# A change to a kernel

A Trainium2 kernel in raw Bass. Each change is traced through the code before it is run; then its result is given, and at the end why.

## The inputs

From the reference program:

~~~python
D_MODEL = 1024
BATCH = 1
SEQ = 256
DEPTH = 1
NSA_HEADS = 8
NSA_KV_GROUPS = 2
NSA_HPG = NSA_HEADS // NSA_KV_GROUPS
NSA_HEAD_DIM = 64
CMP_LEN = 32
CMP_STRIDE = 16
CMP_HIDDEN = 256
SEL_BLOCK = 64
SEL_TOP_N = 16
N_LOCAL_SEL = 2
WINDOW = 512
Q_BLOCK = 128
RET_HEADS = 4
RET_QK_DIM = 128
RET_V_DIM = 256
RET_CHUNK = 128
ROPE_BASE = 10000.0
REL_BUCKETS = 32
REL_MAX_DIST = 128
N_GROUPS = 4
EXPERTS_PER_GROUP = 8
N_EXPERTS = N_GROUPS * EXPERTS_PER_GROUP
EXPERT_TOP_K = 2
EXPERT_FF = 256
EPS = 1e-6
NSA_Q_W = NSA_HEADS * NSA_HEAD_DIM
NSA_KV_W = NSA_KV_GROUPS * NSA_HEAD_DIM
RET_QK_W = RET_HEADS * RET_QK_DIM
RET_V_W = RET_HEADS * RET_V_DIM
SPLITS = (NSA_Q_W, 6 * NSA_KV_W, 3 * NSA_HEADS, RET_QK_W, RET_QK_W, RET_V_W, RET_V_W, D_MODEL, D_MODEL)
IN_PROJ_W = NSA_Q_W + 6 * NSA_KV_W + 3 * NSA_HEADS + 2 * RET_QK_W + 2 * RET_V_W + 2 * D_MODEL
kernel_name = 'hybrid_nsa_retention_hmoe_block'
_drawn_inputs = setup_inputs
def setup_inputs(seed: int = 0) -> dict:
    key = jax.random.key(seed)
    ks = jax.random.split(key, 24)
    f32 = jnp.float32
    def nrm(k, shape, scale):
        return jax.random.normal(k, shape, f32) * scale
    D = D_MODEL
    return {
        'x': nrm(ks[0], (BATCH, SEQ, D), 1.0),
        'rel_bias': nrm(ks[1], (REL_BUCKETS, NSA_HEADS), 0.5),
        'norm_mix': 1.0 + nrm(ks[2], (DEPTH, D), 0.01),
        'w_in': nrm(ks[3], (DEPTH, D, IN_PROJ_W), D ** -0.5),
        'cmp_pos_k': nrm(ks[4], (DEPTH, CMP_LEN, NSA_HEAD_DIM), 0.1),
        'cmp_k_w1': nrm(ks[5], (DEPTH, CMP_LEN * NSA_HEAD_DIM, CMP_HIDDEN), (CMP_LEN * NSA_HEAD_DIM) ** -0.5),
        'cmp_k_w2': nrm(ks[6], (DEPTH, CMP_HIDDEN, NSA_HEAD_DIM), CMP_HIDDEN ** -0.5),
        'cmp_pos_v': nrm(ks[7], (DEPTH, CMP_LEN, NSA_HEAD_DIM), 0.1),
        'cmp_v_w1': nrm(ks[8], (DEPTH, CMP_LEN * NSA_HEAD_DIM, CMP_HIDDEN), (CMP_LEN * NSA_HEAD_DIM) ** -0.5),
        'cmp_v_w2': nrm(ks[9], (DEPTH, CMP_HIDDEN, NSA_HEAD_DIM), CMP_HIDDEN ** -0.5),
        'ret_norm': 1.0 + nrm(ks[10], (DEPTH, RET_V_W), 0.01),
        'w_nsa_up': nrm(ks[11], (DEPTH, NSA_Q_W, D), NSA_Q_W ** -0.5),
        'w_ret_up': nrm(ks[12], (DEPTH, RET_V_W, D), RET_V_W ** -0.5),
        'w_out': nrm(ks[13], (DEPTH, D, D), D ** -0.5),
        'norm_ffn': 1.0 + nrm(ks[14], (DEPTH, D), 0.01),
        'w_router_group': nrm(ks[15], (DEPTH, D, N_GROUPS), D ** -0.5),
        'b_router_group': nrm(ks[16], (DEPTH, N_GROUPS), 0.01),
        'w_router_expert': nrm(ks[17], (DEPTH, D, N_EXPERTS), D ** -0.5),
        'b_router_expert': nrm(ks[18], (DEPTH, N_EXPERTS), 0.01),
        'moe_w_gate': nrm(ks[19], (DEPTH, N_EXPERTS, D, EXPERT_FF), D ** -0.5),
        'moe_w_up': nrm(ks[20], (DEPTH, N_EXPERTS, D, EXPERT_FF), D ** -0.5),
        'moe_w_down': nrm(ks[21], (DEPTH, N_EXPERTS, EXPERT_FF, D), EXPERT_FF ** -0.5),
        'norm_final': 1.0 + nrm(ks[22], (D,), 0.01),
    }
def setup_inputs(seed=0):
    import zlib
    import numpy as np
    out = dict(_drawn_inputs(seed))
    spreads = {}
    factors = {'norm_mix': 3.205,
     'cmp_pos_k': 23.311,
     'ret_norm': 37.26,
     'b_router_group': 40.152,
     'b_router_expert': 32.336,
     'norm_final': 180.055,
     'cmp_pos_v': 63.527,
     'norm_ffn': 8.0}
    for name, (base, spread) in spreads.items():
        noise = np.random.default_rng([zlib.crc32(name.encode()), seed]).standard_normal(out[name].shape)
        drawn = base * np.exp(spread * noise) if base else spread * noise
        out[name] = jnp.asarray(drawn.astype(out[name].dtype))
    for name, factor in factors.items():
        out[name] = (out[name] * factor).astype(out[name].dtype)
    return out
~~~

## The kernel

This version passes the check below. Parts that the changes do not touch are left out, as marked.

~~~python
from contextlib import ExitStack
import numpy as np
import concourse.bass as bass
from concourse import mybir
F32 = mybir.dt.float32
U32 = mybir.dt.uint32
ALU = mybir.AluOpType
ACT = mybir.ActivationFunctionType
AX = mybir.AxisListType.X
P = 128
D, S = 1024, 256
KT = D // P
TT = S // P
HEADS, GROUPS, HD = 8, 2, 64
PAIRS = HEADS // 2
CMP_LEN, CMP_STRIDE, CMP_HID = 32, 16, 256
# ... lines 17 to 19 left out
RH, RQ, RV = 4, 128, 256
NG, EPG, NE, FF = 4, 8, 32, 256
EPS = 1e-6
C = 32
# ... lines 24 to 27 left out
NVEC = 3 * KT + CMP_LEN
NEG = -1e30
COLS = dict(q=0, kv=512, ga=1280, qr=1304, kr=1816, vr=2328, gr=3352, gate_a=4376, gate_r=5400)
SLOT = KT * 512
NSLOT = 4
PARTS0 = 4
def t5_bucket(dist):
    dist = np.maximum(dist, 0)
    exact = BUCKETS // 2
    d = np.maximum(dist, 1).astype(np.float32)
    large = exact + (np.log(d / np.float32(exact)) / np.float32(np.log(MAX_DIST / exact))
                     * np.float32(BUCKETS - exact)).astype(np.int32)
    return np.where(dist < exact, dist, np.minimum(large, BUCKETS - 1))
def shape_tables():
    def onehot(dist):
        t = np.zeros((BUCKETS + 1, dist.size), np.float32)
        t[t5_bucket(dist), np.arange(dist.size)] = 1.0
        t[BUCKETS] = np.where(dist < 0, np.float32(NEG), 0)
        return t
    buckets = onehot(S - 1 - np.arange(S + P))
    ident = np.eye(P, dtype=np.float32)
    pos = np.arange(S, dtype=np.float32)
    half = RQ // 2
    inv = (np.float32(10000.0) ** (-np.arange(half, dtype=np.float32) / np.float32(half))).astype(np.float32)
    ang = (pos[:, None] * inv[None, :]).astype(np.float32)
    cos, sin = np.cos(ang).astype(np.float32), np.sin(ang).astype(np.float32)
    rot = np.stack([np.concatenate([cos, cos], 1), np.concatenate([-sin, sin], 1)], 1)
    rot = rot.reshape(TT, P, 2, RQ).transpose(1, 0, 2, 3).reshape(P, -1)
    logg = np.log(1.0 - 2.0 ** (-5.0 - np.arange(RH)))
    diff = np.arange(S)[None, :] - np.arange(P)[:, None]
    dec = np.where(diff[None] >= 0, np.exp(np.maximum(diff, 0)[None] * logg[:, None, None]), 0) * RQ ** -0.5
    dec = dec.transpose(1, 0, 2).astype(np.float32).reshape(P, -1)
    t = np.arange(S)
    mc = (t[:, None] - (np.arange(NC16) * CMP_STRIDE + CMP_LEN - 1)[None, :] >= 0).astype(np.float32)
    mc = mc.reshape(TT, P, NC16).transpose(1, 0, 2).reshape(P, -1)
    hm = (np.arange(P)[:, None] // NC16 == np.arange(HEADS)[None, :]).astype(np.float32)
# ... lines 64 to 73 stand in the diff
C_DEC = C_ROT + TT * 2 * RQ
C_TRI = C_DEC + RH * S
C_FOLD = C_TRI + P
C_END = C_FOLD + C
BLOCKS = ["qr", "kv0", "kv1", "q", "kr", "w1k", "vr0", "w1v", "vr1", "gr0", "gr1",
          "ga0", "ga1", "gb0", "gb1", "upn", "upr0", "upr1", "out0"]
JOBS = (["qr0", "R", "qr1", "btab"]
        + ["kvcT", "ksT", "vs", "kwT", "vwg", "qT0", "qT1"]
        + ["S0.0", "S0.1", "S1.0", "S1.1", "kr0", "kr1", "S0.2", "S0.3", "S1.2", "S1.3", "hpk", "vr00", "hidk", "vr01", "hpv"]
        + ["PT0.0", "PT0.1", "hidv", "PT1.0", "PT1.1", "vr10", "vr11", "cmpkv", "PT2.0", "PT2.1", "PT3.0", "PT3.1"]
        + ["S0.4", "S0.5", "S1.4", "S1.5", "Sc", "gr00", "gr01", "PcT", "S0.6", "S0.7", "S1.6", "S1.7", "PV0", "PV1"]
        + ["gr10", "gr11", "PT4.0", "PT4.1", "PT5.0", "PT5.1", "rTq0", "rTq1", "rTk0", "rTk1", "PV2"]
        + ["PT6.0", "PT6.1", "PT7.0", "PT7.1", "ga0", "PV3", "ST0", "ST1", "ST2", "ST3", "ga1", "ga2", "ga3"]
        + ["Y00", "Y01", "gb0", "Y10", "Y11", "gb1", "gb2"]
        + [f"yrT{i}" for i in range(4)] + ["gb3"] + [f"up{i}" for i in range(8)])
END_JOBS = [("out0", 4), ("out1", 5), ("out2", 6), ("x2T00", 0), ("x2T01", 1), ("route0", 3), ("out3", 7),
            ("x2T10", 2), ("x2T11", 0), ("route1", 1), ("pos", 2)]
BATCH_C = ["GU0.c", "GU1.c", "T0.c", "GU2.c", "T1.c", "GU3.c", "T2.c", "T3.c", "WT.c"]
GATHER_N, DOWN_C = ["G0.n", "G1.n"], ["O0.c", "O1.c"]
SEG = dict(first=GATHER_N, body=BATCH_C + GATHER_N + DOWN_C, last=BATCH_C + DOWN_C)
SEG_BANK0 = dict(first=len(BATCH_C) % 4, body=0, last=0)
SEG_N = {s: [sum((i + SEG_BANK0[s]) % 4 == b for i in range(len(js))) for b in range(4)] for s, js in SEG.items()}
ROUND_N = [SEG_N["first"][b] + (NB - 1) * SEG_N["body"][b] + SEG_N["last"][b] for b in range(4)]
NBANK = 8
PLACE = {j: (i % NBANK, i // NBANK) for i, j in enumerate(JOBS)}
LAST_N = [len(range(b, len(JOBS), NBANK)) for b in range(NBANK)]
# ... lines 100 to 105 stand in the diff
def build(nc, a, out):
    with ExitStack() as ctx:
        def sb(name, shape, dt=F32):
            return ctx.enter_context(nc.sbuf_tensor(name, shape, dt))
        def sem(name):
            return ctx.enter_context(nc.semaphore(name))
        bank = [ctx.enter_context(nc.psum_tensor(f"bank{i}", [P, 512], F32)) for i in range(NBANK)]
        full = [sem(f"full{i}") for i in range(NBANK)]
        emptied = [sem(f"emptied{i}") for i in range(NBANK)]
        def ps(job):
            return bank[PLACE[job][0]]
        def is_full(job):
            b, n = PLACE[job]
            return full[b], n + 1
        def is_emptied(job):
            b, n = PLACE[job]
            return emptied[b], n + 1
        ring = sb("ring", [P, NSLOT * SLOT])
# ... lines 124 to 130 left out
        hT = pair_a[:, 0:2048].rearrange("p (k t) -> p k t", k=KT)
# ... lines 132 to 136 left out
        relb = sb("relb", [BUCKETS + 1, HEADS])
        vecT = sb("vecT_sb", [P, NVEC])
        etab = sb("etab", [HEADS, 384])
        Tb = sb("Tb", [P, HEADS * S])
# ... lines 141 to 146 left out
        def small(*shape):
            n = int(np.prod(shape))
            v = attention[:, take_at[0]:take_at[0] + n]
            take_at[0] += n
            names = "abcd"[:len(shape)]
            return v.rearrange(f"p ({' '.join(names)}) -> p {' '.join(names)}", **dict(zip(names, shape)))
# ... lines 153 to 164 left out
        Vc = small(HEADS, HD)
        Pc = small(TT, HEADS, NC16)
# ... lines 167 to 169 left out
        mneg = sb("mneg", [P, TT, HEADS, 2])
        mx = sb("mx", [P, TT, HEADS, 2])
        sums = sb("sums", [P, TT, HEADS, 2])
        coef = sb("coef", [P, TT, HEADS, 2])
        wr = sb("wr", [P, KT, NG + NE])
# ... lines 175 to 187 left out
        bdram = nc.dram_tensor("bias_rows", (HEADS, P, 384), F32, kind="Internal").ap()
        ident = cst[:, C_ID:C_ID + P]
        maskc = cst[:, C_MC:C_MC + TT * NC16].rearrange("p (t c) -> p t c", t=TT)
        headmask = cst[:, C_HM:C_HM + HEADS]
        tri = cst[:, C_TRI:C_TRI + P]
        fold = cst[:, C_FOLD:C_FOLD + C]
        iota = cst[:, C_IO:C_IO + NE]
        rot = cst[:, C_ROT:C_ROT + TT * 2 * RQ].rearrange("p (t s d) -> p t s d", t=TT, s=2)
        decay = cst[:, C_DEC:C_DEC + RH * S].rearrange("p (h i) -> p h i", h=RH)
        Tt = Tb[:, :].rearrange("p (h j) -> p h j", h=HEADS)
        yrT = Tb[:, :].rearrange("p (k t) -> p k t", k=KT)
# ... lines 199 to 202 left out
        gate = nsa[:, 0:2 * KT * S].rearrange("p (w k t) -> p w k t", w=2, k=KT)
# ... lines 204 to 207 left out
        hg = m0[:, 768:1792].rearrange("p (k s) -> p k s", k=KT)
# ... lines 209 to 212 left out
        h2T = nsa[:, 2048:4096].rearrange("p (k t) -> p k t", k=KT)
        xe = Tb[:, :].rearrange("p (t d) -> p t d", t=TT)
        xw = Tb[:, :].rearrange("p (k t) -> p k t", k=KT)
# ... lines 216 to 220 left out
        s_xT = [sem(f"xT_loaded{i}") for i in range(2)]
        s_first = [sem(f"first_block_part{i}") for i in range(PARTS0)]
# ... lines 223 to 225 left out
        s_U = [sem(f"bias_rows_loaded{h}") for h in range(HEADS)]
        s_brow, s_out = sem("bias_rows_stored"), sem("out_stored")
# ... lines 228 to 243 left out
        s_out1, s_out0_used = sem("out1_loaded"), sem("out0_used")
        s_sq, s_xn, s_xr, s_w = sem("squares_summed"), sem("x_normed"), sem("expert_input_done"), sem("selection_weights_ready")
        s_wr = sem("router_weights_scaled")
        s_nffn, s_nr = sem("ffn_norm_loaded"), sem("rounds_ready")
        s_sel, s_tanh = sem("selection_ready"), sem("expert_tanh")
        s_shift = sem("slots_shifted")
        s_hch = sem("expert_vector_chain")
        s_M, s_seed, s_sum, s_fsq = sem("membership_ready"), sem("sums_seeded"), sem("sums_complete"), sem("final_squares")
        s_fin, s_fq, s_flast = sem("final_ready"), sem("last_quarter_scaled"), sem("last_quarter_ready")
        def slot(block):
            if block == "out1":
                return pair_b[:, :]
            i = BLOCKS.index(block)
            return ring[:, (i % NSLOT) * SLOT:(i % NSLOT + 1) * SLOT]
        def loaded(block):
            if block == "out1":
                return s_out1, 16
            i = BLOCKS.index(block)
            if i == 0:
                return s_first[PARTS0 - 1], 16
# ... lines 264 to 284 stand in the diff
        GU_res = [b.rearrange("p (k w f) -> p k w f", k=KT, w=2) for b in (slots[2], pair_b[:, :])]
        DW_res = [b.rearrange("p (h k n) -> p h k n", h=2, k=2)
                  for b in (xs[:, :, :].rearrange("p t d -> p (t d)"), x[:, :, :].rearrange("p t d -> p (t d)"), q_and_ya[:, :], attention[:, :])]
        def place(seg, job, r, b=0):
            i = SEG[seg].index(job)
            k = (i + SEG_BANK0[seg]) % 4
            base = LAST_N[k] + i // 4
            if seg != "first":
                base += SEG_N["first"][k]
            if seg == "last":
                base += (NB - 1) * SEG_N["body"][k]
            return k, r * ROUND_N[k] + b * SEG_N["body"][k] + base
        def step_full(*at):
            k, n = place(*at)
            return full[k], n + 1
        def step_out(*at):
            k, n = place(*at)
            return emptied[k], n + 1
        def rounds(eng, body):
            body(0)
            eng.wait_ge(s_nr, 1)
            left = eng.value_load(nround_i[0:1, 0:1], min_val=1, max_val=ROUNDS)
            with eng.If(left > 1):
                with eng.Fori(1, ROUNDS) as r:
                    with eng.If(r < left):
                        body(r)
        block = ctx.enter_context(nc.Block())
        @block.sync
        def _(sp):
            def load(bi):
# ... lines 315 to 342 stand in the diff
            def load_gu(j, e):
                sp.dma_start(GU[j].rearrange("p k w f -> p (k w f)"), expert(gate_up_v, j, e)).then_inc(s_gu[j], 16)
            def load_dw(js, e):
                for h in range(2):
                    for j in js:
                        sp.dma_start(DW[j][:, h, :, :].rearrange("p k n -> p (k n)"),
                                     expert(down_v[:, h, :, :], j, e)).then_inc(s_dw[j][h], 16)
            def load_dw_res(j):
                sp.dma_start(DW_res[j].rearrange("p h k n -> p h (k n)"),
                             down_v[BE + j].rearrange("h p n -> p h n")).then_inc(s_dw_res[j], 16)
            for bi in range(4, BLOCKS.index("upr1") + 1):
                load(bi)
            load_dw((0, 1), 0)
            sp.wait_ge(*is_full("Y11"))
            load_dw((2, 3), 0)
            load_dw_res(0)
            sp.wait_ge(*is_full("PV3"))
# ... lines 360 to 366 stand in the diff
            load_gu(0, 0)
            sp.wait_ge(*is_full("up7"))
            vec(nffn, a["norm_ffn"][0], s_nffn)
            vec(nf, a["norm_final"], s_nf)
            for j in range(1, BE):
                load_gu(j, 0)
            for j in range(NRES):
                if j == 0:
                    sp.wait_ge(s_out0_used, 1)
                else:
                    sp.wait_ge(*is_full("out3"))
                sp.dma_start(GU_res[j].rearrange("p k w f -> p (k w f)"), gate_up_v[BE + j]).then_inc(s_gu_res[j], 16)
            sp.wait_ge(s_seed, 1)
            sp.wait_ge(s_xn, TT)
            load_dw_res(1)
            sp.wait_ge(s_xr, TT)
            load_dw_res(2)
            def one_round(r):
                if not isinstance(r, int):
                    sp.wait_ge(*step_full("last", "O1.c", r - 1))
# ... lines 387 to 389 left out
                def behind(b, job):
                    sp.wait_ge(*step_full("body", job, r, b))
# ... lines 392 to 403 left out
                with sp.Fori(2, NB - 1) as b:
# ... lines 405 to 409 left out
            rounds(sp, one_round)
            for t in range(TT):
                for n in range(2):
                    if 2 * t + n < 3:
                        sp.wait_ge(s_fin, 2 * t + n + 1)
                    else:
                        sp.wait_ge(s_flast, 1)
                    sp.dma_start(out[0, t * P:(t + 1) * P, n * 512:(n + 1) * 512], xe[:, t, n * 512:(n + 1) * 512]).then_inc(s_out, 16)
            sp.wait_ge(s_out, 64)
        @block.gpsimd
        def _(pool):
            pool.memset(st[:, 250:251], -0.5).then_inc(s_ms, 1)
            pool.memset(ones[:, :], 1.0).then_inc(s_ones, 1)
            pool.wait_ge(s_ms, 1)
            def rstd(n, col):
                pool.wait_ge(s_rs, n)
                pool.tensor_tensor(st[:, col + 32:col + 34], st[:, col:col + 2],
                                   st[:, 250:251].broadcast_to((P, 2)), ALU.pow).then_inc(s_rstd, 1)
            pool.memset(relb[:, :], 1.0).then_inc(s_relone, 1)
            pool.wait_ge(s_xw, KT)
            pool.memset(X[:, :, :, :], 0.0)
            pool.memset(Xb[:, :, :, :, :], 0.0)
            pool.memset(Kc[:, :, :, :], 0.0)
            pool.memset(rt[:, :, :], -3e38)
            pool.memset(Pc[:, :, :, :], NEG)
            pool.memset(zeros[:, :], 0.0).then_inc(s_ms, 1)
            rstd(1, 0)
            for i, nm in enumerate(("cmp_k_w2", "cmp_v_w2")):
                pool.dma_start(w2[:, i, :, :], a[nm][0].rearrange("(k p) d -> p k d", p=P)).then_inc(s_small, 16)
            pool.dma_start(wr[:, :, 0:NG], a["w_router_group"][0].rearrange("(k p) g -> p k g", p=P)).then_inc(s_rw, 16)
# ... lines 440 to 445 stand in the diff
                for g in range(GROUPS):
                    win = X[:, i, g, :].rearrange("p (c u two) -> p u c two", u=8, two=2)
                    for hi in range(2):
                        ins = pool.tensor_tensor(Xb[:, i, 8 * hi:8 * hi + 8, g, 0:NCMP], win[:, :, hi:hi + NCMP, 0],
                                                 vecT[:, 24 + 16 * i + 8 * hi:32 + 16 * i + 8 * hi].unsqueeze(2).broadcast_to((P, 8, NCMP)), ALU.add)
            ins.then_inc(s_Xb, 1)
            k = [0]
            def link(ins):
                k[0] += 1
                ins.then_inc(s_plg, 1)
                pool.wait_ge(s_plg, k[0])
            pool.wait_ge(*is_emptied("hidk"))
            pool.wait_ge(*is_emptied("hidv"))
            link(pool.tensor_tensor(hid2[:, :], hid[:, :], hid[:, :], ALU.mult))
            link(pool.tensor_scalar(hid2[:, :], hid2[:, :], 0.044715, 1.0, ALU.mult, ALU.add))
            pool.tensor_tensor(hid2[:, :], hid2[:, :], hid[:, :], ALU.mult).then_inc(s_garg, 1)
            pool.wait_ge(s_th, 1)
            link(pool.tensor_scalar(hid2[:, :], hid2[:, :], 1.0, 1.0, ALU.mult, ALU.add))
            link(pool.tensor_tensor(hid2[:, :], hid2[:, :], hid[:, :], ALU.mult))
            for n in range(2):
                for g in range(GROUPS):
                    c0 = 64 + n * 32 + g * 16
                    ins = pool.tensor_copy(hidv[:, n, g * 64:(g + 1) * 64].rearrange("p (h c) -> p h c", h=4),
                                           hid2[:, c0:c0 + 16].unsqueeze(1).broadcast_to((P, 4, 16)))
# ... lines 470 to 485 left out
        @block.tensor
        def _(pe):
# ... lines 488 to 494 left out
            def have(*jobs):
                for j in jobs:
                    pe.wait_ge(*is_emptied(j))
            def mm(o, l, r, s, e):
                return nc.tensor.matmul(o, l, r, start=s, stop=e)
            def features(job, block, c0s, n=512):
                o = begin(job)
                pe.wait_ge(*loaded(block))
                for i, c0 in enumerate(c0s):
                    for k in range(KT):
                        ins = mm(o[:, i * S:(i + 1) * S], cols(block, n)[:, k, c0:c0 + P], hT[:, k, :], k == 0, k == KT - 1)
                done(job, ins)
            def tokens(job, block, ts, c0, w, n=512, h=hT):
                o = begin(job)
                pe.wait_ge(*loaded(block))
                for i, t in enumerate(ts):
                    for k in range(KT):
                        ins = mm(o[:, i * w:(i + 1) * w], h[:, k, t * P:(t + 1) * P], cols(block, n)[:, k, c0:c0 + w],
                                 k == 0, k == KT - 1)
                done(job, ins)
            def transposes(job, srcs):
                o = begin(job)
                for i, s in enumerate(srcs):
                    ins = nc.tensor.transpose(o[:, i * P:(i + 1) * P], s, ident)
                done(job, ins)
            def scores(t, pr):
# ... lines 521 to 523 left out
                for b in range(2):
                    for i in range(2):
                        rows = slice(i * HD, (i + 1) * HD)
# ... lines 527 to 549 left out
            for k in range(KT):
                if k % 2 == 0:
                    pe.wait_ge(s_first[k // 2], 16)
                pe.wait_ge(s_xw, k + 1)
                ins = mm(o[:, :], xw[:, k, 0:P], cols("qr", 512)[:, k, :], k == 0, k == KT - 1)
            done("qr0", ins)
            o = begin("R")
# ... lines 557 to 560 left out
            done("R", ins)
            tokens("qr1", "qr", (1,), 0, 512, h=xw)
            pe.wait_ge(s_tab, 32)
            o = begin("btab")
            done("btab", mm(o[0:HEADS, 0:384], relb[:, :], buckets[:, :], True, True))
            pe.wait_ge(s_h, 3)
            have("R")
            features("kvcT", "kv0", (0, 128))
            features("ksT", "kv0", (256,))
            tokens("vs", "kv0", (0, 1), 384, 128)
            features("kwT", "kv1", (0,), 280)
            tokens("vwg", "kv1", (0, 1), 128, 152, 280)
# ... lines 573 to 577 left out
            tokens("kr0", "kr", (0,), 0, 512)
            tokens("kr1", "kr", (1,), 0, 512)
            scores(0, 1)
            scores(1, 1)
            def compress_hidden(i, block):
                j = "hp" + "kv"[i]
                o = begin(j)
                pe.wait_ge(*loaded(block))
                w = slot(block).rearrange("p (l n) -> p l n", l=16)
# ... lines 587 to 591 left out
            def fold_hidden(i):
# ... lines 593 to 595 left out
                for n in range(2):
                    ins = mm(o[:, n * 32:(n + 1) * 32], hpart[:, i, n * P:(n + 1) * P], fold, True, True)
                done(j, ins)
            pe.wait_ge(s_Xb, 1)
            compress_hidden(0, "w1k")
            tokens("vr00", "vr0", (0,), 0, 512)
            pe.wait_ge(s_cst2, 16)
            fold_hidden(0)
            tokens("vr01", "vr0", (1,), 0, 512)
            compress_hidden(1, "w1v")
# ... lines 606 to 608 left out
            tokens("vr10", "vr1", (0,), 0, 512)
            tokens("vr11", "vr1", (1,), 0, 512)
# ... lines 611 to 630 left out
            tokens("gr00", "gr0", (0,), 0, 512)
            tokens("gr01", "gr0", (1,), 0, 512)
# ... lines 633 to 639 left out
            tokens("gr10", "gr1", (0,), 0, 512)
            tokens("gr11", "gr1", (1,), 0, 512)
            prob_transposes(4)
            prob_transposes(5)
            for s, nm in enumerate("qk"):
                for t in range(TT):
                    pe.wait_ge(*is_emptied(f"{nm}r{t}"))
                    transposes(f"rT{nm}{t}", [qkr[:, t, s, h * P:(h + 1) * P] for h in range(RH)])
# ... lines 648 to 650 left out
            features("ga0", "ga0", (0, 128))
# ... lines 652 to 657 left out
            features("ga1", "ga0", (256, 384))
            features("ga2", "ga1", (0, 128))
            features("ga3", "ga1", (256, 384))
# ... lines 661 to 674 left out
            features("gb0", "gb0", (0, 128))
            retain(1, 0)
            retain(1, 1)
            features("gb1", "gb0", (256, 384))
            features("gb2", "gb1", (0, 128))
# ... lines 680 to 682 left out
            features("gb3", "gb1", (256, 384))
            have(*[f"PV{i}" for i in range(4)])
            have(*[f"yrT{i}" for i in range(4)])
            for b in ("upn", "upr0", "upr1"):
                pe.wait_ge(*loaded(b))
            wn = slot("upn").rearrange("p (k n) -> p k n", k=4)
            for i in range(KT):
# ... lines 690 to 692 left out
                for k in range(KT):
                    w = slot(f"upr{k // 4}").rearrange("p (k n) -> p k n", k=4)
                    ins = mm(o[:, S:2 * S], w[:, k % 4, i * P:(i + 1) * P], yrT[:, k, :], k == 0, k == KT - 1)
                done(f"up{i}", ins)
            for b in ("out0", "out1"):
                pe.wait_ge(*loaded(b))
            def project(t, n, ks):
                j = f"out{2 * t + n}"
                o = begin(j) if ks[0] == 0 else ps(j)
                for k in ks:
                    w = slot(f"out{k // 4}").rearrange("p (k n) -> p k n", k=4)
                    if t == 0 and n == 0:
                        pe.wait_ge(s_mrg, k + 1)
                    ins = mm(o[:, :], gate[:, 0, k, t * P:(t + 1) * P], w[:, k % 4, n * 512:(n + 1) * 512],
                             k == 0, k == KT - 1)
                    if k == 3 and t == 1 and n == 1:
                        ins.then_inc(s_out0_used, 1)
                if ks[-1] == KT - 1:
# ... lines 711 to 714 left out
            def route(t):
                have(f"x2T{t}0", f"x2T{t}1")
                o = begin(f"route{t}")
                for k in range(KT):
                    ins = mm(o[:, 0:NG + NE], h2T[:, k, t * P:(t + 1) * P], wr[:, k, :], k == 0, k == KT - 1)
# ... lines 720 to 722 left out
            project(0, 0, range(4, KT))
            project(0, 1, range(4, KT))
# ... lines 725 to 727 left out
            project(1, 0, range(6, KT))
            pe.wait_ge(s_wr, 1)
            route(0)
            project(1, 1, range(4, KT))
# ... lines 732 to 738 left out
            def seed(q):
                return add(q, ident, x[:, q // 2, (q % 2) * 512:(q % 2 + 1) * 512], True, False)
# ... lines 741 to 745 left out
            mm(o[:, 0:2 * NE], tri, comb1[:, :, :].rearrange("p t e -> p (t e)"), True, False)
# ... lines 747 to 751 left out
            def steps(seg, r, b, weights):
# ... lines 753 to 769 left out
                def weight_transposes(n):
                    pe.wait_ge(s_w, n + 1)
                    o = start(f"WT.c")
                    for t in range(TT):
                        ins = nc.tensor.transpose(o[:, t * P:(t + 1) * P], selW[:, t, :, :].rearrange("p e s -> p (e s)"), ident)
# ... lines 775 to 787 left out
                def turn(j):
                    out(f"GU{j}.c")
                    o = start(f"T{j}.c")
                    for q in range(4):
                        ins = mm(o[:, q * C:(q + 1) * C], gu_sb[:, j % 2, q * P:(q + 1) * P], fold, True, True)
# ... lines 793 to 828 left out
            def one_round(r):
                def weights(b):
                    second = isinstance(b, int) and b == 1
                    ws = []
                    for j in range(BE):
# ... lines 834 to 842 left out
                        ws.append((gu[0], dw[0], gu[1], dw[1]))
# ... lines 844 to 854 left out
        @block.scalar
        def _(act):
# ... lines 857 to 861 left out
            def copy(job, dst, src, scale=1.0):
                freed(job, nc.scalar.activation(dst, src, ACT.Copy, scale=scale))
# ... lines 864 to 866 left out
            act.dma_start(relb[0:BUCKETS, :], a["rel_bias"]).then_inc(s_tab, 16)
            o = take("btab")
            copy("btab", etab[:, :], o[0:HEADS, 0:384])
# ... lines 870 to 873 left out
            act.wait_ge(*is_emptied("vwg"))
# ... lines 875 to 916 left out
            for t in range(TT):
                o = take(f"vr1{t}")
                copy(f"vr1{t}", vr[:, t, 512:1024], o[:, :])
# ... lines 920 to 945 left out
            for s, nm in enumerate("qk"):
                for t in range(TT):
                    o = take(f"rT{nm}{t}")
                    copy(f"rT{nm}{t}", qkT[:, s, :, t * P:(t + 1) * P], o[:, :].rearrange("p (h i) -> p h i", h=RH))
# ... lines 950 to 966 left out
            def squares(t, n):
                act.wait_ge(*is_emptied(f"out{2 * t + n}"))
# ... lines 969 to 991 left out
            def steps(seg, r, b):
                def out_of(job, dst, src=slice(0, 512)):
                    k, _ = place(seg, job, r, b)
                    act.wait_ge(*step_full(seg, job, r, b))
                    nc.scalar.activation(dst, bank[k][:, src], ACT.Copy).then_inc(emptied[k], 1)
# ... lines 997 to 1012 left out
                out_of("WT.c", selWT[:, :], slice(0, S))
# ... lines 1014 to 1026 left out
                nc.scalar.activation(m0[:, 512 * (q + 1):512 * (q + 2)], bank[4 + q][:, :], ACT.Square,
                                     accum_out=st[:, 210 + q:211 + q]).then_inc(s_fsq, 1)
            act.wait_ge(s_rstd, 9)
            nc.scalar.activation(xe[:, 1, 512:D], bank[7][:, :], ACT.Copy, scale=st[:, 39:40]).then_inc(s_fq, 1)
        @block.vector
        def _(dve):
            chain = [0]
            def link(ins):
                chain[0] += 1
                ins.then_inc(s_dv, 1)
                dve.wait_ge(s_dv, chain[0])
            V = nc.vector
            def take(job):
                dve.wait_ge(*is_full(job))
                return ps(job)
            def freed(job, ins):
                ins.then_inc(emptied[PLACE[job][0]], 1)
            def tsc(o, i, s1, s2, op0, op1):
# ... lines 1045 to 1052 stand in the diff
                ins = V.tensor_tensor_reduce(gr[:, t, :], x[:, t, :], x[:, t, :], 1.0, 0.0, ALU.mult, ALU.add,
                                             st[:, 200 + t:201 + t])
            link(ins)
            tsc(st[:, 0:2], st[:, 200:202], 1.0 / D, EPS, ALU.mult, ALU.add).then_inc(s_rs, 1)
            dve.wait_ge(s_rstd, 1)
            dve.wait_ge(s_cst, 16)
            for t in range(TT):
                tsc(diag[:, t * P:(t + 1) * P], ident, st[:, 32 + t:33 + t], None, ALU.mult, ALU.bypass).then_inc(s_diag, 1)
            o = take("R")
            dve.wait_ge(s_xw, KT)
            for i in range(4):
                ins = V.tensor_tensor(hT[:, 2 * i:2 * i + 2, :], xw[:, 2 * i:2 * i + 2, :],
                                      o[:, 0:S].unsqueeze(1).broadcast_to((P, 2, S)), ALU.mult)
                if i < 3:
                    ins.then_inc(s_h, 1)
            freed("R", ins)
            def rotate(nm, s, t):
                o = take(f"{nm}r{t}")
# ... lines 1071 to 1073 left out
                parts = ((q, ov, rot[:, t, 0:1, :].broadcast_to((P, RH, RQ))),
                         (tmp[:, :, 0:64], ov[:, :, 64:128], rot[:, t, 1:2, 0:64].broadcast_to((P, RH, 64))),
                         (tmp[:, :, 64:128], ov[:, :, 0:64], rot[:, t, 1:2, 64:128].broadcast_to((P, RH, 64))))
                for dst, src, turned in parts:
                    if nm == "q":
                        ins = V.scalar_tensor_tensor(dst, src, st[:, 32 + t:33 + t], turned, ALU.mult, ALU.mult)
                    else:
                        ins = V.tensor_tensor(dst, src, turned, ALU.mult)
                link(ins)
                freed(f"{nm}r{t}", V.tensor_tensor(q, q, tmp, ALU.add))
                dve.wait_ge(*is_emptied(f"{nm}r{t}"))
# ... lines 1085 to 1089 left out
            for par in range(2):
                for g in range(GROUPS):
                    src = o[g * HD:(g + 1) * HD, :].rearrange("p (v t) -> p v t", v=2)[:, :, par:S]
                    ins = V.tensor_copy(X[par * HD:(par + 1) * HD, :, g, 0:S - par], src)
# ... lines 1094 to 1102 left out
            def biased(h):
                dve.wait_ge(s_U[h], 16)
                if h >= 4:
                    dve.wait_ge(*is_full(f"PT{h - 4}.1"))
                for t in range(TT):
# ... lines 1108 to 1110 left out
                    for b in range(2):
                        dst = prob[:, h % 4, b, 0:P] if t == 0 else prob[:, h % 4, b, P:384]
                        ins = V.tensor_tensor_reduce(dst, o[:, b * S:b * S + w], Tt[:, h, S - w:S], 1.0, -3e38, ALU.add, ALU.max,
                                                     mx[:, t, h, b:b + 1])
                    freed(j, ins)
                for t in range(TT):
                    dve.wait_ge(*is_emptied(f"S{t}.{h}"))
# ... lines 1118 to 1125 left out
                        p = prob[:, h % 4, b, 0:P] if t == 0 else prob[:, h % 4, b, P:384]
                        ins = tsc(p, p, coef[:, t, h, b:b + 1], None, ALU.mult, ALU.bypass)
                ins.then_inc(s_prob, 1)
            biased(0)
            biased(1)
            rotate("k", 1, 0)
            rotate("k", 1, 1)
            scaled(0)
            scaled(1)
            biased(2)
            biased(3)
            scaled(2)
            scaled(3)
            o = take("cmpkv")
            dve.wait_ge(s_ac, 4)
            freed("cmpkv", V.scalar_tensor_tensor(Vc[:, :, :], o[:, 64:128].unsqueeze(1).broadcast_to((P, HEADS, HD)), 0.5,
                                                  headmask.unsqueeze(2).broadcast_to((P, HEADS, HD)), ALU.mult, ALU.mult))
            biased(4)
            biased(5)
            o = take("Sc")
            p3 = Pc[:, :, :, :].rearrange("p t h c -> p (t h) c")
            m16, s16 = st[:, 64:80], st[:, 80:96]
            def over_blocks(v):
                return v.unsqueeze(2).broadcast_to((P, TT * HEADS, NC16))
            for t in range(TT):
                j0 = (TT - 1 - t) * P + CMP_LEN - 1
                n = min(NCMP, (S - 1 - j0) // CMP_STRIDE + 1)
                ins = V.tensor_tensor(Pc[:, t, :, 0:n], o[:, t * P:(t + 1) * P].rearrange("p (h c) -> p h c", c=NC16)[:, :, 0:n],
                                      Tt[:, :, j0:j0 + (n - 1) * CMP_STRIDE + 1:CMP_STRIDE], ALU.add)
            freed("Sc", ins)
            dve.wait_ge(*is_emptied("Sc"))
            link(V.tensor_reduce(m16, p3, AX, ALU.max))
            V.tensor_tensor(p3, p3, over_blocks(m16), ALU.subtract).then_inc(s_cm, 1)
            scaled(4)
            dve.wait_ge(s_ce, 1)
            for t in range(TT):
                ins = V.tensor_tensor(Pc[:, t, :, :], Pc[:, t, :, :], maskc[:, t:t + 1, :].broadcast_to((P, HEADS, NC16)), ALU.mult)
            link(ins)
            link(V.tensor_reduce(s16, p3, AX, ALU.add))
            link(tsc(s16, s16, 1e-30, None, ALU.max, ALU.bypass))
            link(V.reciprocal(s16, s16))
            link(V.tensor_tensor(s16.rearrange("p (t h) -> p t h", t=TT), s16.rearrange("p (t h) -> p t h", t=TT),
                                 sg[:, :, 0:HEADS], ALU.mult))
# ... lines 1169 to 1189 left out
            for i, (t, hp) in enumerate(((0, 0), (0, 1), (1, 0), (1, 1))):
# ... lines 1191 to 1204 left out
                if hp == 1:
                    for q in range(2):
                        dve.wait_ge(*is_emptied(f"Y{t}{q}"))
                    if t == 0:
                        for q in ("gr00", "gr01", "gr10", "gr11"):
                            dve.wait_ge(*is_emptied(q))
# ... lines 1211 to 1217 left out
            for i in range(KT):
                o = take(f"up{i}")
                if i % 2 == 0:
                    for w in "ab":
                        dve.wait_ge(*is_emptied(f"g{w}{i // 2}"))
                V.scalar_tensor_tensor(gate[:, 0, i, :], gate[:, 0, i, :], 1.0, o[:, 0:S], ALU.add, ALU.mult)
                freed(f"up{i}", V.scalar_tensor_tensor(gate[:, 1, i, :], gate[:, 1, i, :], 1.0, o[:, S:2 * S], ALU.add, ALU.mult))
                dve.wait_ge(*is_emptied(f"up{i}"))
                V.tensor_tensor(gate[:, 0, i, :], gate[:, 0, i, :], gate[:, 1, i, :], ALU.add).then_inc(s_mrg, 1)
            dve.wait_ge(s_rw, 64)
            V.tensor_tensor(wr[:, :, :], wr[:, :, :], vecT[:, KT:2 * KT].unsqueeze(2).broadcast_to((P, KT, NG + NE)), ALU.mult).then_inc(s_wr, 1)
# ... lines 1229 to 1239 left out
            def router(t):
# ... lines 1241 to 1252 left out
                dve.wait_ge(*is_emptied(f"route{t}"))
                link(V.tensor_tensor(masked, le, rt[:, t, 60:64].unsqueeze(2).broadcast_to((P, NG, EPG)), ALU.add))
# ... lines 1255 to 1278 left out
            dve.wait_ge(*is_emptied("pos"))
# ... lines 1280 to 1295 left out
            def steps(seg, r, b):
                n = r * NB + b
                def out_of(job, dst, src=slice(0, 512)):
                    k, _ = place(seg, job, r, b if seg == "body" else 0)
                    dve.wait_ge(*step_full(seg, job, r, b if seg == "body" else 0))
                    V.tensor_copy(dst, bank[k][:, src]).then_inc(emptied[k], 1)
# ... lines 1302 to 1310 left out
                def batch_cols(v, t, c):
                    return v[:, t, bass.ds(c * BE, BE)].unsqueeze(2).broadcast_to((P, BE, C))
                def select(c):
                    for t in range(TT):
                        V.tensor_tensor(selG[:, t, :, :], iota[:, 0:C].unsqueeze(1).broadcast_to((P, BE, C)),
# ... lines 1316 to 1344 left out
            def one_round(r):
                steps("first", r, 0)
                for b in range(2):
                    steps("body", r, b)
                with dve.Fori(2, NB - 1) as b:
                    steps("body", r, b)
                steps("last", r, NB - 1)
            rounds(dve, one_round)
            dve.wait_ge(s_sum, 1)
            link(V.tensor_copy(m0[:, 2048:2560], bank[7][:, :]))
            link(V.tensor_tensor_reduce(m0[:, 2560:3072], m0[:, 2048:2560], m0[:, 2048:2560], 1.0, 0.0, ALU.mult, ALU.add, st[:, 213:214]))
            for t in range(TT):
                dve.wait_ge(s_fsq, 2 + t)
                link(V.tensor_tensor(st[:, 202 + t:203 + t], st[:, 210 + 2 * t:211 + 2 * t], st[:, 211 + 2 * t:212 + 2 * t], ALU.add))
                tsc(st[:, 6 + t:7 + t], st[:, 202 + t:203 + t], 1.0 / D, EPS, ALU.mult, ALU.add).then_inc(s_rs, 1)
            dve.wait_ge(s_nf, 16)
            for q in range(3):
# ... lines 1362 to 1368 stand in the diff
        return w[0].reshape(NE, KT, P, FF).transpose(0, 2, 1, 3)
    gate_up = np.stack([by_row(gate), by_row(up)], 3).reshape(NE, P, 2 * KT * FF)
    halves = down[0].reshape(NE, FF // P, P, 2, D // 2).transpose(0, 3, 2, 1, 4).reshape(NE, 2, P, D)
    return dict(moe_gate_up=gate_up, moe_down=halves)
def columns(x, norm_mix, norm_ffn, ret_norm, pos_k, pos_v):
# ... lines 1374 to 1385 stand in the diff
        v = np.ascontiguousarray(inputs[name] if name in inputs else tables[name])
        arrays[f"in_{name}"] = v
        aps[name] = nc.dram_tensor(f"in_{name}", v.shape, mybir.dt.from_np(v.dtype), kind="ExternalInput").ap()
    out = nc.dram_tensor("out_0", (1, S, D), F32, kind="ExternalOutput").ap()
    build(nc, aps, out)
    r = run_bass_kernel_spmd(nc, [arrays], core_ids=[0])
    return r.results[0]["out_0"]
~~~

## The check

Each version is built for the chip and then run in the instruction-level simulator with its race detector on. The run must end, and the outputs must be finite and agree with the reference within bounds. A version can fail by a data race, a semaphore race, a deadlock, NaN or inf, wrong values, a read of memory that it has not written, or a refusal by the build. The simulator fills memory that was never written with NaN and refuses most reads of bytes that still belong to an earlier tile.

## Change 1, to the kernel above

~~~diff
--- before.py
+++ after.py
@@ -64,10 +64,10 @@
     io = np.broadcast_to(np.arange(NE, dtype=np.float32), (P, NE))
     tri = (np.arange(P)[:, None] < np.arange(P)[None, :]).astype(np.float32)
     fold = np.tile(np.eye(C, dtype=np.float32), (P // C, 1))
-    packed = np.concatenate([ident, ident[::-1], mc, hm, io, rot, dec, tri, fold], 1)
+    packed = np.concatenate([ident, mc, hm, io, rot, dec, tri, fold], 1)
     return dict(buckets=buckets, packed=np.ascontiguousarray(packed))
-C_ID, C_J = 0, P
-C_MC = 2 * P
+C_ID = 0
+C_MC = P
 C_HM = C_MC + TT * NC16
 C_IO = C_HM + HEADS
 C_ROT = C_IO + NE
@@ -100,6 +100,8 @@
 for _job, _b in END_JOBS:
     PLACE[_job] = (_b, LAST_N[_b])
     LAST_N[_b] += 1
+BLOCK_COLS = {b: 280 * KT if b == "kv1" else 512 * KT for b in BLOCKS + ["out1"]}
+DENSE = {b: (sum(list(BLOCK_COLS.values())[:i]), n) for i, (b, n) in enumerate(BLOCK_COLS.items())}
 LAST_USE = dict(kv0="vs", kv1="vwg", q="qT1", qr="qr1", kr="kr1", w1k="hpk", w1v="hpv", vr0="vr01", vr1="vr11",
                 gr0="gr01", gr1="gr11", ga0="ga1", ga1="ga3", gb0="gb1", gb1="gb3",
                 upn="up7", upr0="up7", upr1="up7", out0="out3", out1="out3")
@@ -264,21 +266,9 @@
             return s_slot[i % NSLOT], 16 * (i // NSLOT + (i % NSLOT > 0))
         def cols(block, n):
             return slot(block)[:, 0:KT * n].rearrange("p (k n) -> p k n", k=KT)
-        w_in = a["w_in"][0].rearrange("(k p) n -> p k n", p=P)
-        SRC = {
-            "kv0": (w_in[:, :, 512:1024], 512), "kv1": (w_in[:, :, 1024:1304], 280), "q": (w_in[:, :, 0:512], 512),
-            "qr": (w_in[:, :, 1304:1816], 512), "kr": (w_in[:, :, 1816:2328], 512),
-            "vr0": (w_in[:, :, 2328:2840], 512), "vr1": (w_in[:, :, 2840:3352], 512),
-            "gr0": (w_in[:, :, 3352:3864], 512), "gr1": (w_in[:, :, 3864:4376], 512),
-            "ga0": (w_in[:, :, 4376:4888], 512), "ga1": (w_in[:, :, 4888:5400], 512),
-            "gb0": (w_in[:, :, 5400:5912], 512), "gb1": (w_in[:, :, 5912:6424], 512),
-        }
-        for nm, src in (("w1k", "cmp_k_w1"), ("w1v", "cmp_v_w1")):
-            SRC[nm] = (a[src][0].rearrange("(k p) n -> p k n", p=P), None)
-        SRC["upn"] = (a["w_nsa_up"][0].rearrange("(k p) n -> p k n", p=P), None)
-        for i in range(2):
-            SRC[f"upr{i}"] = (a["w_ret_up"][0].rearrange("(k p) n -> p k n", p=P)[:, 4 * i:4 * i + 4, :], None)
-            SRC[f"out{i}"] = (a["w_out"][0].rearrange("(k p) n -> p k n", p=P)[:, 4 * i:4 * i + 4, :], None)
+        def dense(block):
+            at, n = DENSE[block]
+            return a["dense"][:, at:at + n]
         slots = [ring[:, i * SLOT:(i + 1) * SLOT] for i in range(NSLOT)]
         GU = [b.rearrange("p (k w f) -> p k w f", k=KT, w=2) for b in (pair_a[:, :], slots[0], slots[1], slots[3])]
         DW = [b.rearrange("p (h k n) -> p h k n", h=2, k=2) for b in (r_X[:, :], r_qkT[:, :], nsa[:, 4096:6144], r_kpad[:, :])]
@@ -315,28 +305,22 @@
                 b = BLOCKS[bi]
                 if bi >= NSLOT:
                     sp.wait_ge(*is_full(LAST_USE[BLOCKS[bi - NSLOT]]))
-                src, n = SRC[b]
-                dst = cols(b, n) if n else slot(b).rearrange("p (k n) -> p k n", k=src.shape[1])
-                sp.dma_start(dst, src).then_inc(loaded(b)[0], 16)
-            for i in range(PARTS0):
-                ks = slice(i * KT // PARTS0, (i + 1) * KT // PARTS0)
-                if i < 2:
-                    sp.dma_start(xw[:, 4 * i:4 * i + 4, :], a["xT"][:, 4 * i:4 * i + 4, :]).then_inc(s_xT[i], 16)
-                sp.dma_start(cols("qr", 512)[:, ks, :], SRC["qr"][0][:, ks, :]).then_inc(s_first[i], 16)
+                sp.dma_start(slot(b)[:, 0:DENSE[b][1]], dense(b)).then_inc(loaded(b)[0], 16)
+            def first_part(i):
+                n = KT * 512 // PARTS0
+                sp.dma_start(slot("qr")[:, i * n:(i + 1) * n], dense("qr")[:, i * n:(i + 1) * n]).then_inc(s_first[i], 16)
+            for i, ks in enumerate((slice(0, 2), slice(2, KT))):
+                sp.dma_start(xw[:, ks, :], a["xT"][:, ks, :]).then_inc(s_xT[i], 16)
+                first_part(i)
             for t in range(TT):
                 sp.dma_start(x[:, t, :], a["x"][0, t * P:(t + 1) * P, :]).then_inc(s_x[t], 16)
+            first_part(2)
+            first_part(3)
             sp.dma_start(cst[:, 0:C_MC], a["packed"][:, 0:C_MC]).then_inc(s_cst, 16)
             load(1)
             sp.dma_start(cst[:, C_MC:C_END], a["packed"][:, C_MC:C_END]).then_inc(s_cst2, 16)
             load(2)
             load(3)
-            sp.wait_ge(*is_emptied("btab"))
-            sp.wait_ge(*is_emptied("R"))
-            sp.dma_start(bdram, etab[:, :].unsqueeze(1).broadcast_to((HEADS, P, 384))).then_inc(s_brow, 16)
-            sp.wait_ge(s_brow, 16)
-            for h in range(HEADS):
-                src = bass.AP(bdram.tensor, h * P * 384 + P - 1, [[383, P], [1, S]])
-                sp.dma_start(Tt[:, h, :], src).then_inc(s_U[h], 16)
             gate_up_v, down_v = a["moe_gate_up"], a["moe_down"]
             def expert(v, j, e):
                 return v[j:NE - BE + j + 1][bass.ds(e, 1)].rearrange("e p n -> (e p) n")
@@ -360,7 +344,7 @@
             load_dw_res(3)
             load(BLOCKS.index("out0"))
             sp.wait_ge(s_y, TT)
-            sp.dma_start(slot("out1").rearrange("p (k n) -> p k n", k=4), SRC["out1"][0]).then_inc(s_out1, 16)
+            sp.dma_start(slot("out1"), dense("out1")).then_inc(s_out1, 16)
             def vec(dst, src, s):
                 sp.dma_start(dst, src.rearrange("(a n) -> a n", a=1).broadcast_to((P, D))).then_inc(s, 16)
             sp.wait_ge(*is_full("yrT3"))
@@ -440,6 +424,13 @@
             pool.dma_start(wr[:, :, NG:NG + NE], a["w_router_expert"][0].rearrange("(k p) g -> p k g", p=P)).then_inc(s_rw, 16)
             pool.dma_start(rbias[:, 0:NG], a["b_router_group"].broadcast_to((P, NG))).then_inc(s_rw, 16)
             pool.dma_start(rbias[:, NG:NG + NE], a["b_router_expert"].broadcast_to((P, NE))).then_inc(s_rw, 16)
+            pool.wait_ge(*is_emptied("btab"))
+            pool.dma_start(bdram, etab[:, :].unsqueeze(1).broadcast_to((HEADS, P, 384))).then_inc(s_brow, 16)
+            pool.wait_ge(*is_emptied("R"))
+            pool.wait_ge(s_brow, 16)
+            for h in range(HEADS):
+                src = bass.AP(bdram.tensor, h * P * 384 + P - 1, [[383, P], [1, S]])
+                pool.dma_start(Tt[:, h, :], src).then_inc(s_U[h], 16)
             pool.wait_ge(*is_emptied("kvcT"))
             pool.wait_ge(s_vec, 16)
             for i in range(2):
@@ -1045,8 +1036,8 @@
                 return V.tensor_scalar(o, i, s1, s2, op0, op1)
             dve.wait_ge(s_vec, 16)
             for k in range(KT):
-                if k % 4 == 0:
-                    dve.wait_ge(s_xT[k // 4], 16)
+                if k in (0, 2):
+                    dve.wait_ge(s_xT[k // 2], 16)
                 tsc(xw[:, k, :], xw[:, k, :], vecT[:, k:k + 1], None, ALU.mult, ALU.bypass).then_inc(s_xw, 1)
             for t in range(TT):
                 dve.wait_ge(s_x[t], 16)
@@ -1362,7 +1353,7 @@
                 t, w = q // 2, slice((q % 2) * 512, (q % 2 + 1) * 512)
                 dve.wait_ge(s_rstd, 8 + t)
                 V.scalar_tensor_tensor(xe[:, t, w], bank[4 + q][:, :], st[:, 38 + t:39 + t], nf[:, w], ALU.mult, ALU.mult).then_inc(s_fin, 1)
-_INS = ["x", "rel_bias", "w_in", "cmp_k_w1", "cmp_k_w2", "cmp_v_w1", "cmp_v_w2", "w_nsa_up", "w_ret_up", "w_out", "norm_ffn", "w_router_group", "b_router_group",
+_INS = ["x", "rel_bias", "cmp_k_w2", "cmp_v_w2", "norm_ffn", "w_router_group", "b_router_group",
         "w_router_expert", "b_router_expert", "norm_final"]
 def expert_rows(gate, up, down):
     def by_row(w):
@@ -1374,12 +1365,27 @@
     xT = x[0].reshape(S, KT, P).transpose(2, 1, 0)
     rows = [np.asarray(v)[0].reshape(-1, P) for v in (norm_mix, norm_ffn, ret_norm, pos_k, pos_v)]
     return dict(xT=xT, vec_cols=np.concatenate(rows, 0).T)
+W_IN = dict(kv0=(512, 1024), kv1=(1024, 1304), q=(0, 512), qr=(1304, 1816), kr=(1816, 2328), vr0=(2328, 2840), vr1=(2840, 3352),
+            gr0=(3352, 3864), gr1=(3864, 4376), ga0=(4376, 4888), ga1=(4888, 5400), gb0=(5400, 5912), gb1=(5912, 6424))
+def dense_rows(w_in, w1k, w1v, nsa_up, ret_up, w_out):
+    whole = dict(w1k=(w1k, 0, 16), w1v=(w1v, 0, 16), upn=(nsa_up, 0, 4), upr0=(ret_up, 0, 4), upr1=(ret_up, 4, 8),
+                 out0=(w_out, 0, 4), out1=(w_out, 4, 8))
+    made = []
+    for b in DENSE:
+        if b in W_IN:
+            w, k0, k1, c0, c1 = w_in, 0, KT, *W_IN[b]
+        else:
+            w, k0, k1 = whole[b]
+            c0, c1 = 0, w.shape[2]
+        made.append(w[0][k0 * P:k1 * P, c0:c1].reshape(k1 - k0, P, c1 - c0).transpose(1, 0, 2).reshape(P, -1))
+    return dict(dense=np.concatenate(made, 1))
 def kernel(**inputs):
     import concourse.bacc as bacc
     from concourse.bass_utils import run_bass_kernel_spmd
     nc = bacc.Bacc("TRN2", target_bir_lowering=False, num_devices=1)
     arrays, aps = {}, {}
     tables = shape_tables()
+    tables.update(dense_rows(*(inputs[n] for n in ("w_in", "cmp_k_w1", "cmp_v_w1", "w_nsa_up", "w_ret_up", "w_out"))))
     tables.update(columns(*(inputs[n] for n in ("x", "norm_mix", "norm_ffn", "ret_norm", "cmp_pos_k", "cmp_pos_v"))))
     tables.update(expert_rows(inputs["moe_w_gate"], inputs["moe_w_up"], inputs["moe_w_down"]))
     for name in _INS + list(tables):
~~~

### Trace

Step 1. The hunks in order.
- `packed` loses `ident[::-1]`. `C_ID = 0`, `C_MC = P`, `C_J` is gone, and every later constant offset falls by 128.
- New host names `BLOCK_COLS` and `DENSE`.
- `SRC` and `w_in` are replaced by `dense(block)`.
- `load` becomes a 2-D copy. The `xT` split becomes k 0:2 and 2:8. `qr` parts go through `first_part`, with the `x` loads between parts 1 and 2. The bias block leaves sync.
- `out1` is loaded from `dense`.
- The bias block (`etab` to `bdram` to `Tt`, with `s_brow` and `s_U`) goes onto gpsimd.
- The vector wait on `s_xT` moves to k 0 and 2.
- `_INS` is shortened, and `W_IN`, `dense_rows` and a `tables.update` are added.

Step 2. Constants. Packed is now ident 128, mc, hm, io, rot, dec, tri, fold. The chain reads `C_MC = P`, `C_HM = C_MC + TT * NC16`, `C_IO = C_HM + HEADS`, `C_ROT = C_IO + NE`, and so on to `C_FOLD + C`. That matches the concatenation piece by piece. Does the shortened first transfer `cst[:, 0:C_MC]` still hold what `s_cst` guards? The diag code reads `ident`, columns 0 to 127, which are all inside. The remainder stays on `s_cst2`. No printed line uses `C_J`. The allocation of `cst` is left out.

Step 3. Dense table. There are 19 names in `BLOCKS` plus `out1`, so 20 entries, 19 of 4096 columns and kv1 of 2240: 80064 in all. qr is at 0, kv0 at 4096, kv1 at 8192, q at 10432, kr at 14528, and out1 last at 75968, ending at 80064. `dense_rows` iterates `DENSE` in that order.
Widths:
- w_in blocks: 8*512 = 4096.
- kv1: 1304-1024 = 280, and 8*280 = 2240.
- w1k: 2048 rows = 16*128 by 256 columns, 4096.
- upn: 4*1024 = 4096.
- upr and out halves: 4*1024 = 4096.

All agree, so no offset slips.

Step 4. Inner layout. `reshape(k, P, c).transpose(1, 0, 2).reshape(P, -1)` puts row k*128+p at partition p, column k*c. Readers use `cols(block, n)` with "p (k n)", n = 280 for kv1, and `w1k` with `l=16`. `upr` uses `k=4` by 1024. These are the bytes that the old rearranged sources produced. The column ranges in `W_IN` repeat those of the deleted `SRC`, for example qr 1304:1816 and gb1 5912:6424. The values are unchanged.

Step 5. Names at build. `inputs[name] if name in inputs else tables[name]` finds `dense` in the tables. The six inputs dropped from `_INS` were read as `a[...]` only through `SRC`, as far as printed lines show. `dense_rows` is called positionally as w_in, w1k, w1v, nsa_up, ret_up, w_out, and the six names passed are in that order. `DENSE` is defined after `BLOCKS` and `KT`.

Step 6. First parts. n = 8*512/4 = 1024 columns.
- i=0 covers k 0 and 1 and signals `s_first[0]`.
- i=1 covers k 2 and 3.
- i=3 covers k 6 and 7 and signals `s_first[3]`.

PE waits `s_first[k // 2]` at k = 0, 2, 4, 6. qr1 waits `loaded("qr")`, which is `s_first[3]`, 16, after qr0 has waited all four. Each semaphore carries one DMA, so the Trainium skill's warning in "DMA: Bandwidth & Descriptors" about two in-flight DMAs filling one count does not apply here.

Step 7. xT. Transfer 0 writes `xw[:, 0:2]` and transfer 1 writes `xw[:, 2:8]`. The vector loop waits `s_xT[0]` at k=0 and `s_xT[1]` at k=2. At k=4 the old wait is absent; is that slice covered? It lies in transfer 1, already waited for in full at k=2. PE then waits `s_xw` of k+1, or of KT by the end. Every scaled slice is covered.

Step 8. Removed sync waits: emptied btab, emptied R and `s_brow` stood before `load(4)`. Could an early load now overwrite something live? `load(4)` (kr) writes slot 0 and waits `is_full("qr1")`; PE reads qr from slot 0 only in qr0 and qr1, and that increment is on qr1's last matmul. `load(5)` writes slot 1 behind full of vs, `load(6)` slot 2 behind vwg, `load(7)` slot 3 behind qT1. The last, upr1 (index 17), waits on gb1. `load_dw((0, 1), 0)` comes after that, far past the uses of X, since PE's compressions waited `s_Xb`; its own reliance on the removed waits is none. Slot semaphores: each successor is issued only after the predecessor's consumer had waited for its full count, so an increment cannot be taken for another.

Step 9. The bias store on gpsimd. `etab` is written by scalar's `copy("btab", ...)`, and `pool.wait_ge(*is_emptied("btab"))` precedes the store. The count is PLACE btab = bank 3, n 0, so emptied[3] >= 1. Is there an earlier tenant of that bank to confuse it? No, it is JOBS index 3, the first.

Step 10. `Tt` aliases `xw` in `Tb`. Readers of `xw`: PE in qr0 and qr1, vector in the `hT` products. Does the new sequence drop one? Emptied btab follows full btab, and PE issues btab after qr1; the same skill's tensor page states that matmuls start and complete in program order, so qr1 has read `xw`. Emptied R is attached to the fourth `hT` product. Both waits stand before the first `pool.dma_start(Tt[:, h, :], src)`, so these overwrites are ordered.

Step 11. `bdram` read after write: `pool.wait_ge(s_brow, 16)` sits between, on the same issuing engine, with the full increment. This is the wait that the DMA page demands, as queue placement alone does not order this read after the write. Addresses: for h=7 the largest is 344064+127+127*383+255 = 393087, below 8*128*384 = 393216. For h=0, p=0 the first is 127. In bounds.

Step 12. Legality on the Pool queue. The DMAs are plain fp32, with no transpose. The store has 8*128 = 1024 runs of 1536 bytes; the router weight loads already on this queue have 128*8 = 1024 runs each. The 8 row loads add 128 runs each. The SBUF page names a 16 KiB per partition carveout; ring 16 KiB/16 B gives 1024 descriptors a partition, and the runs spread over at least 8 engines give about 128 each. No sign of overflow.

Step 13. Deadlock. Gpsimd now stops for btab and R before kvcT. R needs diag, which needs `s_rstd`, from `rstd(1, 0)`, issued earlier by gpsimd. `rstd` needs `s_rs`, from the `x` loads that sync issues without waiting. btab needs `s_tab`, with `relb` memset earlier on gpsimd and loaded by scalar. Neither needs anything gpsimd issues later. `Xb` now follows the bias block, and `biased(0)` waits `s_U[0]`; the `Tt` loads do not wait for kvcT or for scores, so no cycle closes. Vector's X copies also need only the `s_ms` memsets, issued before. The scalar lines ahead of btab are partly left out.

Step 14. Tail. `slot("out1")` is `pair_b[:, :]`, receiving 4096 columns behind `s_y` as before. The next writer of `Tb` (`yrT`) comes after vector has waited every `s_U`, through `biased`.

Step 15. Weighing. No ordering, layout or name fault was found. The riskiest new access is the gpsimd load into `Tt` over `xw`, closed by the pair of waits on btab and R, with `s_brow` closing the DRAM side. The remaining risk is a left-out line that uses `C_J`, `SRC` or `s_xT`. The forecast is that the version will pass.

Verdict before the run: it passes the check (chance of passing: 90 in 100).

### Result

The version failed with a data race.

~~~text
RaceCondition: Single-core race (core 0)
READ(Tb) without proper synchronization with prior op WRITE(Tb) that updates bias_rows_loaded6 to 16, but this READ only waited on bias_rows_loaded6 >= 0. The prior op is SDMA packets on SWDGE queue 0 (qPoolDynamic) engines 0,1,2,3,4,5,6,7,8,9,10,11,12,13,14,15 (#13 on engine 0).
Prior Instruction I-450 :  PL DMACopy out=[dt.float32@Tb_set+1536:[[2048, 128], [1, 256]]] in=[dt.float32@bias_rows_set+295039:[[383, 128], [1, 256]]] queue=qPoolDynamic mode=Copy oob_is_err=True cce_op=AluOpType.bypass single_packet=False ant_dge_precooked=False  update:S[bias_rows_loaded6]+=16
Current Instruction I-3362 : DVE TensorTensor wait:S[full2]>=6 out=[dt.float32@attention_small_set+1328:[[2048, 128], [16, 8], [1, 7]]] in=[dt.float32@bank2_set:[[512, 128], [16, 8], [1, 7]], dt.float32@Tb_set+159:[[2048, 128], [256, 8], [16, 7]]] op=AluOpType.add 
~~~

## Trying a fix

The prior write at `Tb_set+1536`, 6*256, is pool's row load for head 6; its source 295039 is 6*128*384+127. The current read is vector's add into `Pc` in job Sc at t=0: `j0` is 128+31=159, 7 positions, all 8 heads. Vector has run `biased(0)` to `biased(5)`, so it has waited `s_U[0]` to `s_U[5]`; the waits for heads 6 and 7 come later. Likely the gap was hidden before: `Tt` loads preceded the `kr` and later block loads on sync, whose strongly ordered completions PE awaited before Sc. Moving them to `pool.dma_start(Tt[:, h, :], src)` removed that cover. A repair must make vector wait for heads 6 and 7 before this only printed all-head read, which keeps the pool queue.

~~~diff
--- before.py
+++ after.py
@@ -1135,4 +1135,6 @@
             biased(5)
             o = take("Sc")
+            for h in (6, 7):
+                dve.wait_ge(s_U[h], 16)
             p3 = Pc[:, :, :, :].rearrange("p t h c -> p (t h) c")
             m16, s16 = st[:, 64:80], st[:, 80:96]
~~~

With the two waits, vector has the full count of all eight row loads before it reads `Tt` across heads. Each `s_U[h]` carries one DMA, so 16 is exact, and the later waits in `biased(6)` and `biased(7)` stay satisfied. Pool issues all rows before its wait on kvcT and needs nothing from Sc, so no cycle closes. The risk left is another access that the sync order covered, in a left-out line. A pass is likely. Chance of passing: 88 in 100.

The patched version passed the check.

The pass confirms that two direct waits, on `s_U[6]` and `s_U[7]`, close the reported race; the patched version was not run on a chip. It cures the fault: the read takes bytes of heads 6 and 7, each of the two loads now has its full count waited for before the read, and the bias block stays on gpsimd. It gives up only starting the `Sc` add before those rows have landed. That the old sync loads gave cover rests partly on left-out lines, and no run tested it alone.

## Why change 1 failed

The rule is that a read must be ordered after the landing of each DMA whose bytes it takes, by that DMA's full increment or by another that is sure to land after its writes. Vector waits for that increment one head at a time inside `biased(h)`. By the Trainium skill's DMA page, an SDMA engine's semaphore increment lands after every earlier write from that engine. That likely protected the `Sc` read through later sync loads; no printed later DMA on the Pool queue gives such cover. A chip could be harmed too, for nothing printed in change 1 holds the `Sc` read back until the rows of heads 6 and 7 have landed.

The trace in hindsight. No step visited the `Sc` read. Step 10 checked only overwrites of `xw`. Step 13 followed `biased(0)` for deadlock. Step 14 said vector "has waited every `s_U`, through `biased`", which holds for `yrT` but was never tried on readers between `biased(5)` and the later heads.

Step 8 listed the explicit waits removed from sync and omitted the ordering that went with the queue: later sync loads behind the `Tt` loads. Step 15's conclusion that there is no ordering fault, and its ranking of the overwrite of `xw` as the riskiest new access, are therefore false. So is its claim that the remaining risk lay in a left-out line, since the faulty read is printed. The waits on btab and R do order that overwrite, and `s_brow` the DRAM side, but none of them orders the reads of `Tt`. The dense-table totals in step 3 and the offsets in step 11 recount correctly.

To carry over. When DMAs move from one issuing queue to another, list every reader of their destination, with its full index range, and match each to a wait for that DMA's full count, made by the reader's engine or reached through another engine's semaphore. A reader without one may have been relying on a later DMA of the old queue, and that cover has to be shown again or replaced by a wait.
